# A change to a kernel

A Trainium2 kernel in raw Bass. Each change is traced through the code before it is run; then its result is given, and at the end why.

## The inputs

From the reference program:

~~~python
D_MODEL = 1024
BATCH = 1
SEQ = 1024
DEPTH = 1
GRID_W = 64
CTX_LEN = 256
D_SSD = D_MODEL
SSD_HEADDIM = 64
SSD_HEADS = D_SSD // SSD_HEADDIM
SSD_GROUPS = 4
SSD_HEADS_PER_GROUP = SSD_HEADS // SSD_GROUPS
SSD_STATE = 128
CONV_W = 5
CHUNK = 128
CONV_DIM = D_SSD + 2 * SSD_GROUPS * SSD_STATE
D_FOURIER = D_MODEL // 2
FOURIER_GROUPS = 4
FOURIER_CH = D_FOURIER // FOURIER_GROUPS
D_MIX = D_SSD + D_FOURIER
D_PROJ = D_SSD + CONV_DIM + 2 * SSD_HEADS + D_FOURIER
N_EXPERT_GROUPS = 4
EXPERTS_PER_GROUP = 8
N_EXPERTS = N_EXPERT_GROUPS * EXPERTS_PER_GROUP
TOP_K_INNER = 2
D_EXPERT = D_MODEL // 2
EXPERT_BLOCK = 128
EPS = 1e-6
SSM_WIDTH = D_MODEL // 2
SSM_GROUP_CH = 16
SSM_GROUPS = SSM_WIDTH // SSM_GROUP_CH
SSM_STATE = 64
SGU_WIDTH = D_MODEL // 2
SGU_HEADS = 8
SGU_HEAD_DIM = SGU_WIDTH // SGU_HEADS
SGU_CHUNK = 128
IN_WIDTH = SSM_WIDTH + 2 * SGU_WIDTH
N_GROUPS = 4
N_EXPERTS_2 = N_GROUPS * EXPERTS_PER_GROUP
TOP_K = 2
D_FF_EXPERT = D_MODEL // 2
def setup_inputs(seed=0):
    out = dict(first_inputs(seed))
    for name, value in second_inputs(seed + 1).items():
        if name != "x":
            out[name + "_2"] = value
    return out
def setup_inputs(seed=0):
    import zlib
    import numpy as np
    out = dict(_drawn_inputs(seed))
    spreads = {}
    factors = {}
    for name, (base, spread) in spreads.items():
        noise = np.random.default_rng([zlib.crc32(name.encode()), seed]).standard_normal(out[name].shape)
        drawn = base * np.exp(spread * noise) if base else spread * noise
        out[name] = jnp.asarray(drawn.astype(out[name].dtype))
    for name, factor in factors.items():
        out[name] = (out[name] * factor).astype(out[name].dtype)
    return out
~~~

## The kernel

This version passes the check below. Parts that the changes do not touch are left out, as marked.

~~~python
import math
from contextlib import ExitStack
import concourse.bass as bass
from concourse import mybir
P = 128
D = 1024
SEQ = 1024
T = SEQ // P
J = D // P
N_EXPERTS = 32
# ... lines 11 to 16 stand in the diff
TINY = 1e-37
POOL_DMA_SEMAPHORES = 9
PAD = 4 * SEQ
F32 = mybir.dt.float32
F32R = mybir.dt.float32r
I32 = mybir.dt.int32
U32 = mybir.dt.uint32
ALU = mybir.AluOpType
ACT = mybir.ActivationFunctionType
AX = mybir.AxisListType
def bc(ap, n, axis):
    wide = ap.unsqueeze(axis)
    shape = list(wide.shape)
    shape[axis] = n
    return wide.broadcast_to(shape)
def moe_phase(nc, tag, x_in, mod, norm_w, w_rg, b_rg, w_re, b_re, w_gate, w_up, w_down, yrows, pool_dma, keep):
# ... lines 33 to 36 left out
    NE, NG = w_gate.shape[0], w_re.shape[0]
# ... lines 38 to 42 left out
    with ExitStack() as ctx:
# ... lines 44 to 49 left out
        X, ident = kept("X", [P, T, D]), kept("ident", [P, P])
        gate1, gate2, ss, rstd = (kept(n, [P, T]) for n in ("gate1", "gate2", "ss", "rstd"))
        pos1, pos2 = kept("pos1", [P, T], I32), kept("pos2", [P, T], I32)
        NB = NPAIR + 2
        NHI = NB * PAIR // SB
        WF = J // 2 * NF
        idx_a, idx_b = (sb(n, [P, NB], I32) for n in ("idxa", "idxb"))
        idx_w, first = sb("idxw", [P, NB], I32), sb("first", [P, 1], I32)
# ... lines 58 to 62 left out
        wide.append(w_down.rearrange("e (p c) d -> (e p) (c d)", c=JF))
# ... lines 64 to 67 left out
        with ExitStack() as c2:
            def sb2(name, shape, dt=F32):
                return c2.enter_context(nc.sbuf_tensor(f"{tag}_{name}", shape, dt))
# ... lines 71 to 86 left out
            iota_p = sb2("iota_p", [P, 1])
            tokf = sb2("tokf", [P, T])
            iota_s = sb2("iota_s", [P, NHI])
# ... lines 90 to 110 left out
            cnt = sb2("cnt", [P, NE])
            nbig, nsml = sb2("nbig", [P, NE]), sb2("nsml", [P, NE])
            thr = sb2("thr", [P, NE])
            onese = sb2("onese", [P, NE])
            bend, send = sb2("bend", [P, NE]), sb2("send", [P, NE])
            bst, sst = sb2("bst", [P, NE]), sb2("sst", [P, NE])
            sbase, bbase = sb2("sbase", [P, NE]), sb2("bbase", [P, NE])
            half, npair, over, gain = (sb2(n, [P, 1]) for n in ("half", "npair", "over", "gain"))
            slot = sb2("slot", [P, T, NE])
            place = sb2("place", [P, T, NE])
            pr = sb2("pr", [P, T, NE])
            posf = sb2("posf", [P, T])
            early = sb2("early", [P, NE])
# ... lines 124 to 130 stand in the diff
            ps_l = ps2("ps_l", [P, T, 64])
            ps_q = ps2("ps_q", [P, 2, 512])
            ps_r, ps_c = (ps_q[:, 0, h * T * NE:(h + 1) * T * NE].rearrange("p (t e) -> p t e", e=NE) for h in range(2))
            ps_f = ps_q[:, 1, 0:2 * NB].rearrange("p (c i) -> p c i", c=2)
            ps_e = ps_q[:, 0, 0:NB]
            s_x = [sem(f"x{i}") for i in range(T)]
            s_par = sem("par")
            s_wr, s_br, s_wrc = sem("wr"), sem("br"), sem("wrc")
            s_sh = sem("sh")
            s_const = sem("const")
            s_sq = sem("sq")
            s_var = sem("var")
            s_rstd = sem("rstd")
# ... lines 144 to 159 left out
            with nc.Block() as block:
# ... lines 161 to 182 left out
                def _(pool):
                    nc.gpsimd.iota(iota_e[:, :], [[1, NE]], base=0, channel_multiplier=0,
                                   allow_small_or_imprecise_dtypes=True).then_inc(s_const, 1)
                    nc.gpsimd.iota(iota_p[:, :], [[0, 1]], base=0, channel_multiplier=1,
# ... lines 187 to 189 left out
                    nc.gpsimd.iota(iota_s[:, :], [[1, NHI]], base=0, channel_multiplier=0,
# ... lines 191 to 302 left out
                def _(v):
                    n = [0]
                    def link(ins):
                        n[0] += 1
                        ins.then_inc(s_d, 1)
                        v.wait_ge(s_d, n[0])
# ... lines 309 to 364 left out
                    link(nc.vector.tensor_reduce(sg[:, :], eg[:, :, :], AX.X, ALU.add))
# ... lines 366 to 374 left out
                    link(nc.vector.tensor_scalar(nbig[:, :], cnt[:, :], 1.0 / P, (P - 1.0) / P - 0.5 + 0.5 / P, ALU.mult, ALU.add))
                    link(nc.vector.tensor_scalar(nbig[:, :], nbig[:, :], ROUND, None, ALU.add))
                    link(nc.vector.tensor_scalar(nbig[:, :], nbig[:, :], -ROUND, None, ALU.add))
                    link(nc.vector.scalar_tensor_tensor(out=nbig[:, :], in0=cnt[:, :], scalar=SB + 0.5, in1=nbig[:, :],
                                                        op0=ALU.is_gt, op1=ALU.mult))
                    link(nc.vector.tensor_scalar(nbig[:, 0:1], nbig[:, 0:1], 1.0, None, ALU.max))
                    link(nc.vector.tensor_scalar(thr[:, :], nbig[:, :], float(P), None, ALU.mult))
                    link(nc.vector.tensor_tensor(nsml[:, :], cnt[:, :], thr[:, :], ALU.is_gt))
                    link(nc.vector.memset(nsml[:, 1:2], 1.0))
                    for n_, end, st in ((nbig, bend, bst), (nsml, send, sst)):
                        link(nc.vector.tensor_tensor_scan(end[:, :], onese[:, :], n_[:, :], 0.0, ALU.mult, ALU.add))
                        link(nc.vector.tensor_tensor(st[:, :], end[:, :], n_[:, :], ALU.subtract))
                    n_big, n_sml = bend[:, NE - 1:NE], send[:, NE - 1:NE]
                    v.sem_inc(s_step, 1)
                    link(nc.vector.tensor_tensor(half[:, :], n_big, n_sml, ALU.add))
                    link(nc.vector.tensor_scalar(half[:, :], half[:, :], 0.5, 0.25, ALU.mult, ALU.add))
# ... lines 391 to 397 stand in the diff
                    link(nc.vector.tensor_scalar(sbase[:, :], sbase[:, :], gain[:, 0:1], over[:, 0:1], ALU.mult, ALU.add))
                    link(nc.vector.scalar_tensor_tensor(out=sbase[:, :], in0=sst[:, :], scalar=float(PAIR), in1=sbase[:, :],
                                                        op0=ALU.mult, op1=ALU.add))
                    link(nc.vector.tensor_tensor(sbase[:, :], sbase[:, :], thr[:, :], ALU.subtract))
                    link(nc.vector.tensor_scalar(bbase[:, :], bst[:, :], float(PAIR), None, ALU.mult))
                    v.sem_inc(s_step, 1)
                    link(nc.vector.tensor_tensor(slot[:, :, :], ps_r[:, :, :], Tc[:, :, :], ALU.add))
                    link(nc.vector.tensor_scalar(place[:, :, :], slot[:, :, :], 1.0 / P, 0.5 / P - 0.5, ALU.mult, ALU.add))
                    link(nc.vector.tensor_scalar(place[:, :, :], place[:, :, :], ROUND, None, ALU.add))
                    link(nc.vector.tensor_scalar(place[:, :, :], place[:, :, :], -ROUND, None, ALU.add))
                    link(nc.vector.scalar_tensor_tensor(out=place[:, :, :], in0=place[:, :, :], scalar=float(PAIR - P),
                                                        in1=bc(bbase[:, :], T, 1), op0=ALU.mult, op1=ALU.add))
                    link(nc.vector.tensor_tensor(place[:, :, :], place[:, :, :], bc(sbase[:, :], T, 1), ALU.subtract))
                    link(nc.vector.tensor_tensor(pr[:, :, :], slot[:, :, :], bc(thr[:, :], T, 1), ALU.is_lt))
                    link(nc.vector.tensor_tensor(place[:, :, :], place[:, :, :], pr[:, :, :], ALU.mult))
                    link(nc.vector.tensor_tensor(place[:, :, :], place[:, :, :], bc(sbase[:, :], T, 1), ALU.add))
                    link(nc.vector.tensor_tensor(slot[:, :, :], slot[:, :, :], place[:, :, :], ALU.add))
                    for Mk, pos in ((M1, pos1), (M2, pos2)):
                        link(nc.vector.tensor_tensor(pr[:, :, :], Mk[:, :, :], slot[:, :, :], ALU.mult))
                        link(nc.vector.tensor_reduce(posf[:, :], pr[:, :, :], AX.X, ALU.add))
                        k = 0 if pos is pos1 else 1
                        nc.vector.tensor_copy(pos[:, :], posf[:, :])
                        link(nc.vector.tensor_scalar(ph[:, :], posf[:, :], 1.0 / SB, 0.5 / SB - 0.5, ALU.mult, ALU.add))
                        link(nc.vector.tensor_scalar(ph[:, :], ph[:, :], ROUND, None, ALU.add))
                        link(nc.vector.tensor_scalar(ph[:, :], ph[:, :], -ROUND, None, ALU.add))
                        link(nc.vector.scalar_tensor_tensor(out=pl[:, :], in0=ph[:, :], scalar=-float(SB), in1=posf[:, :],
                                                            op0=ALU.mult, op1=ALU.add))
                        link(nc.vector.tensor_tensor(ol[:, k, :, :], bc(iota_s[:, 0:SB], T, 1), bc(pl[:, :], SB, 2), ALU.is_equal))
# ... lines 426 to 432 stand in the diff
                    link(nc.vector.tensor_scalar(upper[:, :], iota_p[:, :], SB - 0.5, 2.0 * PAD, ALU.is_gt, ALU.add))
                    v.wait_ge(s_ft, 1)
# ... lines 435 to 458 stand in the diff
    return X, ident, gate1, gate2, ss, rstd, pos1, pos2, s_ga
def mixed_moe(nc, tag, mix, mod, norm_w, w_rg, b_rg, w_re, b_re, w_gate, w_up, w_down, final_w, x_out, yrows, pool_dma):
    xr_dram = nc.dram_tensor(f"{tag}_xr", (SEQ, D), F32, kind="Internal").ap()
    blk_dram = nc.dram_tensor(f"{tag}_blk", (1, 4 * NPAIR), I32, kind="Internal").ap()
    out_t = x_out.rearrange("(t p) d -> t p d", p=P)
    xr_t = xr_dram.rearrange("(t p) d -> t p d", p=P)
    NE, NG = w_gate.shape[0], w_re.shape[0]
    EG = NE // NG
    NF = w_gate.shape[2]
# ... lines 468 to 473 stand in the diff
        def sem(name):
            return ctx.enter_context(nc.semaphore(f"{tag}_{name}"))
        X = sb("X", [P, T, D])
        ident = sb("ident", [P, P])
        NB = NPAIR + 2
        NHI = NB * PAIR // SB
        gate1, gate2, ss, rstd = (sb(n, [P, T]) for n in ("gate1", "gate2", "ss", "rstd"))
        pos1, pos2 = sb("pos1", [P, T], I32), sb("pos2", [P, T], I32)
        idx_a, idx_b = (sb(n, [P, NB], I32) for n in ("idxa", "idxb"))
        idx_w, first = sb("idxw", [P, NB], I32), sb("first", [P, 1], I32)
        WF = J // 2 * NF
        RXS = 4
# ... lines 486 to 493 left out
        wide.append(w_down.rearrange("e (p c) d -> (e p) (c d)", c=JF))
# ... lines 495 to 498 left out
        with ExitStack() as c2:
            size = [4 * (D + D // 2 + 12 * WF)]
            def sb2(name, shape, dt=F32):
                size[0] += 4 * math.prod(shape[1:])
                return c2.enter_context(nc.sbuf_tensor(f"{tag}_{name}", shape, dt))
            def ps2(name, shape, dt=F32):
                return c2.enter_context(nc.psum_tensor(f"{tag}_{name}", shape, dt))
            ph, pl = sb2("ph", [P, T]), sb2("pl", [P, T])
            oh, ol = sb2("oh", [P, 2, T, NHI]), sb2("ol", [P, 2, T, SB])
            dg, eg = sb2("dg", [P, T, NG]), sb2("eg", [P, T, NG])
            sg, de, e2, den, posf = (sb2(n, [P, T]) for n in ("sg", "de", "e2", "den", "posf"))
            M2, slot, place, pr = (sb2(n, [P, T, NE]) for n in ("M2", "slot", "place", "pr"))
            nbig, nsml, thr, bend, send, bst, sst, sbase, bbase, early = (
                sb2(n, [P, NE]) for n in ("nbig", "nsml", "thr", "bend", "send", "bst", "sst", "sbase", "bbase", "early"))
# ... lines 513 to 519 stand in the diff
            xs = sb2("xs", [P, RXS, D])
            xT = sb2("xT", [P, J, P])
            srow, shrow = sb2("srow", [P, D]), sb2("shrow", [P, D])
            nrow = X[:, T - 1, :]
            wr = sb2("wr", [P, J, NG + NE])
            wrg, wre = sb2("wrg", [P, J, NG]), sb2("wre", [P, NG, J, EG])
            br = sb2("br", [P, NG + NE])
            SU, ones = sb2("SU", [P, P]), sb2("ones", [P, P])
            iota_e, iota_p = sb2("iota_e", [P, NE]), sb2("iota_p", [P, 1])
            tokf, iota_s = sb2("tokf", [P, T]), sb2("iota_s", [P, NHI])
            nb0, onese = sb2("nb0", [P, NE]), sb2("onese", [P, NE])
            L, LE = sb2("L", [P, T, 8 + NE]), sb2("LE", [P, T, NE])
            mg, igf, me, ief = (sb2(n, [P, T, 8]) for n in ("mg", "igf", "me", "ief"))
# ... lines 533 to 539 left out
            ps_f = acc[:, 1, 0:2 * NB].rearrange("p (c i) -> p c i", c=2)
            ps_e = acc[:, 0, 0:NB]
# ... lines 542 to 551 left out
            with nc.Block() as block:
                @block.sync
                def _(sp):
# ... lines 555 to 564 left out
                    sp.wait_ge(s_d, 2)
                    mix_residual(sp, T - 1)
                    def row_store(t):
                        sp.wait_ge(s_xs, t + 1)
                        sp.dma_start(xr_t[t], xs[:, t % RXS, :]).then_inc(s_sr[t % RXS], 16)
                    for t in range(T - 1):
                        row_store(t)
                    sp.wait_ge(s_mm, LAST)
                    for p in range(6):
                        if p == 1:
                            row_store(T - 1)
                        sp.dma_start(w_b[p][:, :], piece_b(1, p)).then_inc(s_wb[p], 16)
                    for r in range(RXS):
# ... lines 578 to 583 stand in the diff
                                   allow_small_or_imprecise_dtypes=True).then_inc(s_const, 1)
                    nc.gpsimd.iota(tokf[:, :], [[P, T]], base=-PAD, channel_multiplier=1,
                                   allow_small_or_imprecise_dtypes=True).then_inc(s_const, 1)
                    nc.gpsimd.iota(iota_s[:, :], [[1, NHI]], base=0, channel_multiplier=0,
                                   allow_small_or_imprecise_dtypes=True).then_inc(s_const, 1)
                    nc.gpsimd.memset(ones[:, :], 1.0).then_inc(s_const, 1)
                    pool.wait_ge(s_const, 5)
                    nc.gpsimd.affine_select(out=SU[:, :], in_=ones[:, :], compare_op=ALU.is_gt, fill=0.0, base=0,
                                            pattern=[[1, P]], channel_multiplier=-1).then_inc(s_const, 1)
                    nc.gpsimd.affine_select(out=ident[:, :], in_=ones[:, :], compare_op=ALU.is_equal, fill=0.0,
                                            base=0, pattern=[[1, P]], channel_multiplier=-1).then_inc(s_const, 1)
                    pool.wait_ge(s_wr, 32)
                    nc.gpsimd.tensor_copy(wr[:, :, 0:NG], wrg[:, :, :]).then_inc(s_wrc, 1)
# ... lines 597 to 702 left out
                def _(v):
                    n = [0]
                    def link(ins):
                        n[0] += 1
                        ins.then_inc(s_d, 1)
                        v.wait_ge(s_d, n[0])
# ... lines 709 to 773 left out
                    link(nc.vector.scalar_tensor_tensor(out=nbig[:, :], in0=ps_n, scalar=1.0 / P, in1=nb0[:, :], op0=ALU.mult, op1=ALU.add))
                    link(nc.vector.tensor_scalar(nbig[:, :], nbig[:, :], ROUND, None, ALU.add))
                    link(nc.vector.tensor_scalar(nbig[:, :], nbig[:, :], -ROUND, None, ALU.add))
                    link(nc.vector.scalar_tensor_tensor(out=nbig[:, :], in0=ps_n, scalar=SB + 0.5, in1=nbig[:, :],
                                                        op0=ALU.is_gt, op1=ALU.mult))
                    link(nc.vector.tensor_scalar(nbig[:, 0:1], nbig[:, 0:1], 1.0, None, ALU.max))
                    link(nc.vector.tensor_scalar(thr[:, :], nbig[:, :], float(P), None, ALU.mult))
                    link(nc.vector.tensor_tensor(nsml[:, :], ps_n, thr[:, :], ALU.is_gt))
                    link(nc.vector.memset(nsml[:, 1:2], 1.0))
                    for n_, end, st in ((nbig, bend, bst), (nsml, send, sst)):
                        link(nc.vector.tensor_tensor_scan(end[:, :], onese[:, :], n_[:, :], 0.0, ALU.mult, ALU.add))
                        link(nc.vector.tensor_tensor(st[:, :], end[:, :], n_[:, :], ALU.subtract))
                    n_big, n_sml = bend[:, NE - 1:NE], send[:, NE - 1:NE]
                    v.sem_inc(s_step, 1)
                    link(nc.vector.tensor_tensor(half[:, :], n_big, n_sml, ALU.add))
                    link(nc.vector.tensor_scalar(half[:, :], half[:, :], 0.5, 0.25, ALU.mult, ALU.add))
# ... lines 790 to 796 stand in the diff
                    link(nc.vector.tensor_scalar(sbase[:, :], sbase[:, :], gain[:, 0:1], over[:, 0:1], ALU.mult, ALU.add))
                    link(nc.vector.scalar_tensor_tensor(out=sbase[:, :], in0=sst[:, :], scalar=float(PAIR), in1=sbase[:, :],
                                                        op0=ALU.mult, op1=ALU.add))
                    link(nc.vector.tensor_tensor(sbase[:, :], sbase[:, :], thr[:, :], ALU.subtract))
                    link(nc.vector.tensor_scalar(bbase[:, :], bst[:, :], float(PAIR), None, ALU.mult))
                    v.sem_inc(s_step, 1)
                    v.wait_ge(s_rank, 2)
                    link(nc.vector.tensor_scalar(place[:, :, :], ps_r, 1.0 / P, 0.5 / P - 0.5, ALU.mult, ALU.add))
                    link(nc.vector.tensor_scalar(place[:, :, :], place[:, :, :], ROUND, None, ALU.add))
                    link(nc.vector.tensor_scalar(place[:, :, :], place[:, :, :], -ROUND, None, ALU.add))
                    link(nc.vector.scalar_tensor_tensor(out=place[:, :, :], in0=place[:, :, :], scalar=float(PAIR - P),
                                                        in1=bc(bbase[:, :], T, 1), op0=ALU.mult, op1=ALU.add))
                    link(nc.vector.tensor_tensor(place[:, :, :], place[:, :, :], bc(sbase[:, :], T, 1), ALU.subtract))
                    link(nc.vector.tensor_tensor(pr[:, :, :], ps_r, bc(thr[:, :], T, 1), ALU.is_lt))
# ... lines 811 to 813 left out
                    for Mk, pos in ((M1, pos1), (M2, pos2)):
                        link(nc.vector.tensor_tensor(pr[:, :, :], Mk[:, :, :], slot[:, :, :], ALU.mult))
                        link(nc.vector.tensor_reduce(posf[:, :], pr[:, :, :], AX.X, ALU.add))
                        k = 0 if pos is pos1 else 1
                        nc.vector.tensor_copy(pos[:, :], posf[:, :])
                        link(nc.vector.tensor_scalar(ph[:, :], posf[:, :], 1.0 / SB, 0.5 / SB - 0.5, ALU.mult, ALU.add))
                        link(nc.vector.tensor_scalar(ph[:, :], ph[:, :], ROUND, None, ALU.add))
                        link(nc.vector.tensor_scalar(ph[:, :], ph[:, :], -ROUND, None, ALU.add))
                        link(nc.vector.scalar_tensor_tensor(out=pl[:, :], in0=ph[:, :], scalar=-float(SB), in1=posf[:, :],
                                                            op0=ALU.mult, op1=ALU.add))
                        link(nc.vector.tensor_tensor(ol[:, k, :, :], bc(iota_s[:, 0:SB], T, 1), bc(pl[:, :], SB, 2), ALU.is_equal))
                        nc.vector.tensor_tensor(oh[:, k, :, :], bc(iota_s[:, :], T, 1), bc(ph[:, :], NHI, 2), ALU.is_equal)
                        nc.vector.tensor_tensor(ol[:, k, :, :], ol[:, k, :, :], bc(tokf[:, :], SB, 2), ALU.mult).then_inc(s_pos, 1)
                        v.wait_ge(s_pos, k + 1)
                    v.wait_ge(s_eg, 2)
                    link(nc.vector.tensor_reduce(sg[:, :], eg[:, :, :], AX.X, ALU.add))
                    link(nc.vector.scalar_tensor_tensor(out=den[:, :], in0=e2[:, :], scalar=1.0, in1=sg[:, :],
# ... lines 831 to 837 stand in the diff
                    link(nc.vector.tensor_scalar(upper[:, :], iota_p[:, :], SB - 0.5, 2.0 * PAD, ALU.is_gt, ALU.add))
                    v.wait_ge(s_ft, 1)
# ... lines 840 to 863 stand in the diff
        moe_tail(nc, tag, sem, X, x_a, ident, ss, rstd, gate1, gate2, pos1, pos2, yrows, s_ga, final_w, out_t)
def mixed_output(nc, m_dram, w_v, x_rows, gate):
    K, R = D // P, 4
    def alloc(to, tag):
        wh, wl = (to.enter_context(nc.sbuf_tensor(f"{tag}_{n}", [P, K, D], F32R)) for n in ("wh", "wl"))
        mh, ml = (to.enter_context(nc.sbuf_tensor(f"{tag}_{n}", [P, K, SEQ], F32R)) for n in ("mh", "ml"))
        grow = to.enter_context(nc.sbuf_tensor(f"{tag}_grow", [P, D], F32))
        return (wh, wl, mh, ml, grow), 4 * (2 * K * D + 2 * K * SEQ + D)
    def programs(nc, tag, ctx, sem, mixed, ring, X, acc, s_mm, s_y, s_x):
        wh, wl, mh, ml, grow = mixed
        s_raw = [sem(f"raw{r}") for r in range(R)]
        s_hi, s_lo, s_g, s_t = (sem(k) for k in ("hi", "lo", "sg", "st2"))
        units = []
# ... lines 877 to 931 left out
        def sb2(name, shape, dt=F32):
            return c2.enter_context(nc.sbuf_tensor(f"{tag}_{name}", shape, dt))
# ... lines 934 to 963 left out
                def link(ins):
                    n[0] += 1
                    ins.then_inc(s_v, 1)
                    v.wait_ge(s_v, n[0])
# ... lines 968 to 1290 left out
        self.engine, self.semaphore, self.n = engine, semaphore, 0
# ... lines 1292 to 1464 left out
H, G, HD, NS, CW = 16, 4, 64, 128, 5
# ... lines 1466 to 1471 left out
def mixer1_in(nc, x_t, c_t, mod, norm1, w_v, conv_w, conv_b, ssd_norm, dt_bias, a_log, ident, masks, cwb, bT, cT,
# ... lines 1473 to 1476 left out
    NCH, RO = F0 + G, 3
# ... lines 1478 to 1494 left out
    with ExitStack() as ctx:
# ... lines 1496 to 1559 left out
        with nc.Block() as block:
            @block.gpsimd
            def _(pool):
# ... lines 1563 to 1565 left out
                for tile, op, sign in ((ident, ALU.is_equal, 1), (LE_, ALU.is_ge, 1), (GT, ALU.is_gt, -1),
                                       (GE, ALU.is_ge, -1), (LT, ALU.is_gt, 1)):
# ... lines 1568 to 1927 left out
def ssd_scan(nc, masks, ident, xs_dram, b_dram, bT, cT, eend, etot, acs, lnd, a_dram, d_skip, z_dram, y_dram, ssq):
    LE_, GT, GE, LT, ONE = masks
    jobs = []
    for a, b in zip(list(range(T, TT)) + list(range(T)), list(reversed(range(T, TT))) + list(reversed(range(T)))):
# ... lines 1932 to 1935 left out
    for k, i in enumerate(lat):
        if jobs[i][1] in seen:
            close.append(k)
# ... lines 1939 to 2193 left out
def fourier(nc, f_dram, fh, fl, w_four, dft, rot, mod_parts):
    C, NB = G * P, 2
    CB = C // NB
    with ExitStack() as ctx:
# ... lines 2198 to 2203 left out
        used = list(nc.released_uncleared_semaphores)
# ... lines 2205 to 2219 left out
        with nc.Block() as block:
            @block.gpsimd
            def _(pool):
                mod_clear(pool)
                pool.sem_clear(range(min(used), max(used) + 1))
# ... lines 2225 to 2234 left out
            def _(pe):
# ... lines 2236 to 2255 left out
                for g in range(G):
                    pe.wait_ge(s_g, g * NB // G + 1)
# ... lines 2258 to 2281 left out
            def _(v):
# ... lines 2283 to 2289 left out
                def butterflies(n):
                    v.wait_ge(s_ev, 4 * G // NB * (n + 1))
# ... lines 2292 to 2347 left out
def mixer1_out(nc, tag, fh, fl, y_dram, ssq, ncol, w_y, w_f, x_rows, gate, out_rows):
    KY, KF, R, TH, RX = J, G, 4, T // 2, 3
    K = KY + KF
    korder = list(range(KY, K)) + list(range(KY))
    with ExitStack() as ctx:
# ... lines 2353 to 2367 left out
        for k in korder:
            units.append(("w", k, 0))
            if k < KY:
                units.append(("y", k, 0))
# ... lines 2372 to 2643 left out
def mixer2_front(nc, h_t, mod, norm1, w_in, w_gate, b_gate, a_re, a_im, b_re, b_im, c_re, c_im, d_skip, log_step,
                 w_glu, b_glu, ln_g, ln_b, sgu_w, sgu_b, combine, yrows, final_w, ya_dram, yb_dram, gates, area, ahead):
    X, ident, gate1, gate2, ss1, rstd1, pos1, pos2, s_ga = combine
# ... lines 2647 to 2649 left out
    NCH, NB = L0 + M2, G0 + 2
# ... lines 2651 to 2669 left out
    with ExitStack() as ctx:
# ... lines 2671 to 2728 left out
        with ExitStack() as st:
# ... lines 2730 to 2779 left out
            with nc.Block() as block:
                @block.gpsimd
                def _(pool):
# ... lines 2783 to 2793 left out
                    nc.gpsimd.affine_select(out=tril[:, :], in_=ones[:, :], compare_op=ALU.is_ge, fill=0.0, base=0,
# ... lines 2795 to 2797 left out
                    for n in range(NB + 2):
                        low(pool, n)
                @block.sync
                def _(sp):
# ... lines 2802 to 2831 left out
                    for n in range(3, NB + 2):
# ... lines 2833 to 2838 left out
                def _(pe):
# ... lines 2840 to 2912 left out
                    for n in range(2, NB):
# ... lines 2914 to 2926 left out
                def _(act):
# ... lines 2928 to 2980 left out
                    for i, (n, g) in enumerate(order[0:done[NB - 1]]):
# ... lines 2982 to 3170 left out
        with ExitStack() as st:
# ... lines 3172 to 3211 left out
            with nc.Block() as block:
                @block.gpsimd
                def _(pool):
                    for n in range(NB + 2, NCH):
                        low(pool, n)
                @block.sync
                def _(sp):
# ... lines 3219 to 3221 left out
                    for n in range(NB + 2, NB + 7):
# ... lines 3223 to 3230 left out
                    for n in range(NB + 7, NCH):
# ... lines 3232 to 3245 left out
                def _(pe):
# ... lines 3247 to 3286 left out
                    for i, (n, g) in enumerate(order[done[NB - 1]:]):
# ... lines 3288 to 3304 left out
                def _(act):
# ... lines 3306 to 3334 left out
                    for i, (n, g) in enumerate(order[done[NB - 1]:]):
# ... lines 3336 to 3464 left out
                            ahead_low(v, (1, 2, 5).index(k))
def mixer2_phase(nc, h_in, mod, norm1, w_in, w_gate, b_gate, a_re, a_im, b_re, b_im, c_re, c_im, d_skip, log_step,
                 w_glu, b_glu, ln_g, ln_b, sgu_w, sgu_b, w_a, w_b, w_out, combine, keep, yrows, final_w):
    h_t = h_in.rearrange("(t p) d -> t p d", p=P)
    yb_dram = nc.dram_tensor("x2_yb", (P, M2, SEQ), F32, kind="Internal").ap()
    ya_dram = nc.dram_tensor("x2_ya", (P, M2, SEQ), F32, kind="Internal").ap()
    m_dram = nc.dram_tensor("x2_m", (P, D // P, SEQ), F32, kind="Internal").ap()
    gates = nc.dram_tensor("x2_gates", (2, D // P, P, SEQ), F32, kind="Internal").ap()
    with keep, ExitStack() as both:
        area = both.enter_context(nc.sbuf_tensor("x2_area", [P, 2, J, SEQ], F32R))
        ahead = branch_ahead(nc, both, area, combine[0], yb_dram, w_b)
        mixer2_front(nc, h_t, mod, norm1, w_in, w_gate, b_gate, a_re, a_im, b_re, b_im, c_re, c_im, d_skip, log_step,
# ... lines 3477 to 3482 stand in the diff
        @block.gpsimd
        def _(pool):
            pool.sem_clear(range(min(used), max(used) + 1))
def two_blocks(nc, i, out):
    with ExitStack() as ctx:
        pool_dma = [ctx.enter_context(nc.semaphore(f"pool_dma{k}")) for k in range(2 * POOL_DMA_SEMAPHORES)]
        run_blocks(nc, i, out, pool_dma)
def run_blocks(nc, i, out, pool_dma):
    mod1 = nc.dram_tensor("mod1", (2, 6 * D), F32, kind="Internal").ap()
    yrows = nc.dram_tensor("yrows", (NPAIR * PAIR, D), F32, kind="Internal").ap()
    mod2 = nc.dram_tensor("mod2", (1, 6 * D), F32, kind="Internal").ap()
    stage = [nc.dram_tensor(f"stage{k}", (SEQ, D), F32, kind="Internal").ap() for k in range(2)]
    mod_phase(nc, [i["c"][0], i["c_ctx"]], i["w_mod"][0][:, 0:2 * D], i["b_mod"][0][0:2 * D], mod1[:, 0:2 * D])
    mixer1_phase(nc, i["x"][0], i["ctx"][0], mod1, *(i[n][0] for n in (
        "norm1", "w_in", "conv_w", "conv_b", "dt_bias", "a_log", "d_skip", "ssd_norm", "w_four", "w_out")),
        i["dft"], i["rot"], yrows, stage[0],
        (i["c"][0], i["w_mod"][0][:, 2 * D:], i["b_mod"][0][2 * D:], mod1[0:1, 2 * D:]),
        [(i["c_2"][0], i["w_ada_2"][0], i["b_ada_2"][0], mod2)])
    free_semaphores(nc)
    keep = ExitStack()
    combine = moe_phase(nc, "m1", stage[0], mod1[0], *(i[n][0] for n in (
        "norm2", "w_rg", "b_rg", "w_re", "b_re", "w_eg", "w_eu", "w_ed")), yrows, pool_dma[:POOL_DMA_SEMAPHORES], keep)
    free_semaphores(nc)
    mix = mixer2_phase(nc, stage[1], mod2[0], *(i[n + "_2"][0] for n in (
# ... lines 3507 to 3513 stand in the diff
def kernel(**inputs):
    import numpy as _np
    import concourse.bacc as _bacc
    from concourse import mybir as _mybir
    from concourse.bass_utils import run_bass_kernel_spmd as _run
    nc = _bacc.Bacc("TRN2", target_bir_lowering=False, num_devices=1)
    arrays, args = {}, {}
    dft, rot = dft_tables()
    for name, a in list(inputs.items()) + [("dft", dft), ("rot", rot)]:
        a = _np.ascontiguousarray(a)
        arrays[f"in_{name}_dram"] = a
        args[name] = nc.dram_tensor(f"in_{name}_dram", a.shape, _mybir.dt.from_np(a.dtype), kind="ExternalInput").ap()
    out = nc.dram_tensor("out_0_dram", (1, SEQ, D), F32, kind="ExternalOutput").ap()
# ... lines 3527 to 3529 left out
~~~

## The check

Each version is built for the chip and then run in the instruction-level simulator with its race detector on. The run must end, and the outputs must be finite and agree with the reference within bounds. A version can fail by a data race, a semaphore race, a deadlock, NaN or inf, wrong values, a read of memory that it has not written, or a refusal by the build. The simulator fills memory that was never written with NaN and refuses most reads of bytes that still belong to an earlier tile. The race detector takes semaphore waits and drains, with what follows from them, as order. Queue order serves between TensorE's matmuls and transposes, except in the row-tile case below; on another engine it does not order a compute instruction's write after an earlier compute instruction's read, whatever the distance. It also counts as data races, when nothing orders them, two engines on one PSUM bank and 32-partition quadrant, reads included; two matmuls from different row tiles of one tiling mode into one bank and quadrant; and two Pool instructions in which different Q7 cores both read or both write the same 16 partitions, the cores being counted from each operand's start partition. A wait on an engine's compute instruction covers its earlier compute instructions. Most reads of SBUF or PSUM bytes last written under another tensor's name are refused, padding included.

## Change 1, to the kernel above

~~~diff
--- before.py
+++ after.py
@@ -11,6 +11,7 @@
 SB = 64
 PAIR = P + SB
 NPAIR = 32
+MID = 10
 EPS = 1e-6
 NEG = -1e30
 ROUND = 1.5 * 2.0 ** 23
@@ -124,7 +125,8 @@
             later = sb2("later", [P, 1])
             isbig, upper = sb2("isbig", [P, 1]), sb2("upper", [P, 1])
             spread, weight, again = (sb2(n, [P, NB]) for n in ("spread", "weight", "again"))
-            filled = sb2("filled", [P, 1])
+            filled, room, hole, closed, past = (sb2(n, [P, 1]) for n in ("filled", "room", "hole", "closed", "past"))
+            behind, empty = sb2("behind", [P, NE]), sb2("empty", [P, NB])
             idf = sb2("idf", [P, 4])
             ids = sb2("ids", [P, 4], I32)
             ps_t = ps2("ps_t", [P, 2, J, P])
@@ -391,7 +393,15 @@
                     link(nc.vector.tensor_scalar(half[:, :], half[:, :], ROUND, None, ALU.add))
                     link(nc.vector.tensor_scalar(half[:, :], half[:, :], -ROUND, None, ALU.add))
                     link(nc.vector.tensor_tensor(npair[:, :], half[:, :], n_big, ALU.max))
-                    link(nc.vector.tensor_tensor(over[:, :], n_big, npair[:, :], ALU.subtract))
+                    link(nc.vector.tensor_tensor(room[:, :], npair[:, :], n_big, ALU.subtract))
+                    link(nc.vector.tensor_scalar(behind[:, :], bst[:, :], float(MID), None, ALU.is_ge))
+                    link(nc.vector.scalar_tensor_tensor(out=bst[:, :], in0=behind[:, :], scalar=room[:, 0:1], in1=bst[:, :],
+                                                        op0=ALU.mult, op1=ALU.add))
+                    link(nc.vector.tensor_tensor(behind[:, :], behind[:, :], nbig[:, :], ALU.mult))
+                    link(nc.vector.tensor_reduce(hole[:, :], behind[:, :], AX.X, ALU.add))
+                    link(nc.vector.tensor_tensor(hole[:, :], n_big, hole[:, :], ALU.subtract))
+                    link(nc.vector.tensor_tensor(closed[:, :], hole[:, :], room[:, :], ALU.add))
+                    link(nc.vector.tensor_tensor(over[:, :], hole[:, :], npair[:, :], ALU.subtract))
                     link(nc.vector.tensor_scalar(over[:, :], over[:, :], float(PAIR), None, ALU.mult))
                     link(nc.vector.tensor_scalar(gain[:, :], over[:, :], -1.0, float(P), ALU.mult, ALU.add))
                     link(nc.vector.tensor_scalar(sbase[:, :], sst[:, :], npair[:, 0:1], None, ALU.is_lt))
@@ -426,7 +436,12 @@
                         nc.vector.tensor_tensor(oh[:, k, :, :], bc(iota_s[:, :], T, 1), bc(ph[:, :], NHI, 2), ALU.is_equal)
                         nc.vector.tensor_tensor(ol[:, k, :, :], ol[:, k, :, :], bc(tokf[:, :], SB, 2), ALU.mult).then_inc(s_pos, 1)
                         v.wait_ge(s_pos, k + 1)
-                    link(nc.vector.tensor_scalar(early[:, :], bend[:, :], iota_p[:, 0:1], None, ALU.is_le))
+                    link(nc.vector.tensor_scalar(past[:, :], iota_p[:, :], closed[:, 0:1], -1.0, ALU.is_ge, ALU.mult))
+                    link(nc.vector.scalar_tensor_tensor(out=isbig[:, :], in0=iota_p[:, :], scalar=hole[:, 0:1], in1=past[:, :],
+                                                        op0=ALU.is_lt, op1=ALU.subtract))
+                    link(nc.vector.scalar_tensor_tensor(out=past[:, :], in0=past[:, :], scalar=room[:, 0:1], in1=iota_p[:, :],
+                                                        op0=ALU.mult, op1=ALU.add))
+                    link(nc.vector.tensor_scalar(early[:, :], bend[:, :], past[:, 0:1], None, ALU.is_le))
                     link(nc.vector.tensor_reduce(idf[:, 0:1], early[:, :], AX.X, ALU.add))
                     link(nc.vector.tensor_scalar(early[:, :], send[:, :], iota_p[:, 0:1], None, ALU.is_le))
                     link(nc.vector.tensor_reduce(idf[:, 1:2], early[:, :], AX.X, ALU.add))
@@ -435,24 +450,27 @@
                     nc.vector.tensor_scalar(idx_a[:, :], ps_f[:, 0, :], float(PAD), None, ALU.add).then_inc(s_fi, 1)
                     nc.vector.tensor_scalar(idx_b[:, :], ps_f[:, 1, :], 2.0, upper[:, 0:1], ALU.mult, ALU.add).then_inc(s_fi, 1)
                     link(nc.vector.tensor_scalar(later[:, :], iota_p[:, :], npair[:, 0:1], None, ALU.add))
-                    link(nc.vector.tensor_tensor(later[:, :], later[:, :], n_big, ALU.subtract))
+                    link(nc.vector.tensor_tensor(later[:, :], later[:, :], hole[:, :], ALU.subtract))
                     link(nc.vector.tensor_scalar(early[:, :], send[:, :], later[:, 0:1], None, ALU.is_le))
                     link(nc.vector.tensor_reduce(idf[:, 3:4], early[:, :], AX.X, ALU.add))
-                    link(nc.vector.tensor_tensor(isbig[:, :], iota_p[:, :], n_big, ALU.is_lt))
                     link(nc.vector.tensor_tensor(idf[:, 0:1], idf[:, 0:1], idf[:, 3:4], ALU.subtract))
                     link(nc.vector.scalar_tensor_tensor(out=idf[:, 0:1], in0=idf[:, 0:1], scalar=isbig[:, 0:1], in1=idf[:, 3:4],
                                                         op0=ALU.mult, op1=ALU.add))
-                    link(nc.vector.tensor_scalar(idf[:, 0:2], idf[:, 0:2], float(NE - 1), None, ALU.min))
+                    link(nc.vector.tensor_scalar(idf[:, 1:2], idf[:, 1:2], float(NE - 1), None, ALU.min))
                     link(nc.vector.tensor_copy(idf[:, 2:3], npair[:, :]))
                     nc.vector.tensor_copy(ids[:, :], idf[:, :]).then_inc(s_blk, 1)
                     nc.vector.tensor_scalar(spread[:, :], ident[:, 0:NB], idf[:, 0:1], None, ALU.mult).then_inc(s_spread, 1)
                     v.wait_ge(s_we, 1)
                     link(nc.vector.tensor_scalar(weight[:, :], ps_e, float(P), iota_p[:, 0:1], ALU.mult, ALU.add))
                     link(nc.vector.tensor_tensor(again[:, 1:NB], weight[:, 1:NB], weight[:, 0:NB - 1], ALU.is_equal))
-                    link(nc.vector.tensor_scalar(filled[:, :], n_sml, n_big, npair[:, 0:1], ALU.add, ALU.subtract))
-                    link(nc.vector.tensor_tensor(filled[:, :], filled[:, :], n_big, ALU.max))
+                    link(nc.vector.tensor_scalar(filled[:, :], n_sml, npair[:, 0:1], 0.0, ALU.subtract, ALU.max))
+                    link(nc.vector.tensor_tensor(filled[:, :], filled[:, :], hole[:, :], ALU.add))
                     link(nc.vector.scalar_tensor_tensor(out=again[:, 1:NB], in0=iota_s[:, 1:NB], scalar=filled[:, 0:1],
                                                         in1=again[:, 1:NB], op0=ALU.is_ge, op1=ALU.add))
+                    link(nc.vector.scalar_tensor_tensor(out=again[:, 1:NB], in0=iota_s[:, 1:NB], scalar=npair[:, 0:1],
+                                                        in1=again[:, 1:NB], op0=ALU.is_ge, op1=ALU.add))
+                    link(nc.vector.tensor_scalar(empty[:, :], iota_s[:, 0:NB], closed[:, 0:1], None, ALU.is_ge))
+                    link(nc.vector.tensor_tensor(again[:, 1:NB], again[:, 1:NB], empty[:, 1:NB], ALU.subtract))
                     link(nc.vector.scalar_tensor_tensor(out=idx_w[:, 1:NB], in0=again[:, 1:NB], scalar=8.0 * NE * P,
                                                         in1=weight[:, 1:NB], op0=ALU.mult, op1=ALU.add))
         expert_pairs(nc, tag, w_a, w_b, s_wa, s_wb, wide, idx_w, piece_b, NE, NF, xr_dram, xr_half, blk_dram, yrows, ident, s_xb, sem, idx_a, idx_b, x_a, x_b, mod[5 * D:6 * D])
@@ -468,6 +486,7 @@
     JF = NF // P
     s_xb, s_ga, s_wa = pool_dma[0:2], pool_dma[2:6], pool_dma[6:9]
     xr_half = xr_dram.rearrange("s (h d) -> (s h) d", h=2)
+    stale = stale_semaphores(nc)
     with ExitStack() as ctx:
         def sb(name, shape, dt=F32):
             return ctx.enter_context(nc.sbuf_tensor(f"{tag}_{name}", shape, dt))
@@ -513,7 +532,8 @@
             half, npair, over, gain, later, isbig, upper = (
                 sb2(n, [P, 1]) for n in ("half", "npair", "over", "gain", "later", "isbig", "upper"))
             spread, weight, again = (sb2(n, [P, NB]) for n in ("spread", "weight", "again"))
-            filled = sb2("filled", [P, 1])
+            filled, room, hole, closed, past = (sb2(n, [P, 1]) for n in ("filled", "room", "hole", "closed", "past"))
+            behind, empty = sb2("behind", [P, NE]), sb2("empty", [P, NB])
             idf, ids = sb2("idf", [P, 4]), sb2("ids", [P, 4], I32)
             if mixed_bytes > size[0]:
                 sb2("pad", [P, (mixed_bytes - size[0]) // 4])
@@ -578,6 +598,7 @@
                         sp.wait_ge(s_sr[r], 16 * (T // RXS))
                 @block.gpsimd
                 def _(pool):
+                    clear_semaphores(pool, stale)
                     nc.gpsimd.iota(iota_e[:, :], [[1, NE]], base=0, channel_multiplier=0,
                                    allow_small_or_imprecise_dtypes=True).then_inc(s_const, 1)
                     nc.gpsimd.iota(iota_p[:, :], [[0, 1]], base=0, channel_multiplier=1,
@@ -790,7 +811,15 @@
                     link(nc.vector.tensor_scalar(half[:, :], half[:, :], ROUND, None, ALU.add))
                     link(nc.vector.tensor_scalar(half[:, :], half[:, :], -ROUND, None, ALU.add))
                     link(nc.vector.tensor_tensor(npair[:, :], half[:, :], n_big, ALU.max))
-                    link(nc.vector.tensor_tensor(over[:, :], n_big, npair[:, :], ALU.subtract))
+                    link(nc.vector.tensor_tensor(room[:, :], npair[:, :], n_big, ALU.subtract))
+                    link(nc.vector.tensor_scalar(behind[:, :], bst[:, :], float(MID), None, ALU.is_ge))
+                    link(nc.vector.scalar_tensor_tensor(out=bst[:, :], in0=behind[:, :], scalar=room[:, 0:1], in1=bst[:, :],
+                                                        op0=ALU.mult, op1=ALU.add))
+                    link(nc.vector.tensor_tensor(behind[:, :], behind[:, :], nbig[:, :], ALU.mult))
+                    link(nc.vector.tensor_reduce(hole[:, :], behind[:, :], AX.X, ALU.add))
+                    link(nc.vector.tensor_tensor(hole[:, :], n_big, hole[:, :], ALU.subtract))
+                    link(nc.vector.tensor_tensor(closed[:, :], hole[:, :], room[:, :], ALU.add))
+                    link(nc.vector.tensor_tensor(over[:, :], hole[:, :], npair[:, :], ALU.subtract))
                     link(nc.vector.tensor_scalar(over[:, :], over[:, :], float(PAIR), None, ALU.mult))
                     link(nc.vector.tensor_scalar(gain[:, :], over[:, :], -1.0, float(P), ALU.mult, ALU.add))
                     link(nc.vector.tensor_scalar(sbase[:, :], sst[:, :], npair[:, 0:1], None, ALU.is_lt))
@@ -831,7 +860,12 @@
                                                         op0=ALU.add, op1=ALU.mult))
                     link(nc.vector.reciprocal(gate1[:, :], den[:, :]))
                     link(nc.vector.tensor_tensor(gate2[:, :], gate1[:, :], e2[:, :], ALU.mult))
-                    link(nc.vector.tensor_scalar(early[:, :], bend[:, :], iota_p[:, 0:1], None, ALU.is_le))
+                    link(nc.vector.tensor_scalar(past[:, :], iota_p[:, :], closed[:, 0:1], -1.0, ALU.is_ge, ALU.mult))
+                    link(nc.vector.scalar_tensor_tensor(out=isbig[:, :], in0=iota_p[:, :], scalar=hole[:, 0:1], in1=past[:, :],
+                                                        op0=ALU.is_lt, op1=ALU.subtract))
+                    link(nc.vector.scalar_tensor_tensor(out=past[:, :], in0=past[:, :], scalar=room[:, 0:1], in1=iota_p[:, :],
+                                                        op0=ALU.mult, op1=ALU.add))
+                    link(nc.vector.tensor_scalar(early[:, :], bend[:, :], past[:, 0:1], None, ALU.is_le))
                     link(nc.vector.tensor_reduce(idf[:, 0:1], early[:, :], AX.X, ALU.add))
                     link(nc.vector.tensor_scalar(early[:, :], send[:, :], iota_p[:, 0:1], None, ALU.is_le))
                     link(nc.vector.tensor_reduce(idf[:, 1:2], early[:, :], AX.X, ALU.add))
@@ -840,24 +874,27 @@
                     nc.vector.tensor_scalar(idx_a[:, :], ps_f[:, 0, :], float(PAD), None, ALU.add).then_inc(s_fi, 1)
                     nc.vector.tensor_scalar(idx_b[:, :], ps_f[:, 1, :], 2.0, upper[:, 0:1], ALU.mult, ALU.add).then_inc(s_fi, 1)
                     link(nc.vector.tensor_scalar(later[:, :], iota_p[:, :], npair[:, 0:1], None, ALU.add))
-                    link(nc.vector.tensor_tensor(later[:, :], later[:, :], n_big, ALU.subtract))
+                    link(nc.vector.tensor_tensor(later[:, :], later[:, :], hole[:, :], ALU.subtract))
                     link(nc.vector.tensor_scalar(early[:, :], send[:, :], later[:, 0:1], None, ALU.is_le))
                     link(nc.vector.tensor_reduce(idf[:, 3:4], early[:, :], AX.X, ALU.add))
-                    link(nc.vector.tensor_tensor(isbig[:, :], iota_p[:, :], n_big, ALU.is_lt))
                     link(nc.vector.tensor_tensor(idf[:, 0:1], idf[:, 0:1], idf[:, 3:4], ALU.subtract))
                     link(nc.vector.scalar_tensor_tensor(out=idf[:, 0:1], in0=idf[:, 0:1], scalar=isbig[:, 0:1], in1=idf[:, 3:4],
                                                         op0=ALU.mult, op1=ALU.add))
-                    link(nc.vector.tensor_scalar(idf[:, 0:2], idf[:, 0:2], float(NE - 1), None, ALU.min))
+                    link(nc.vector.tensor_scalar(idf[:, 1:2], idf[:, 1:2], float(NE - 1), None, ALU.min))
                     link(nc.vector.tensor_copy(idf[:, 2:3], npair[:, :]))
                     nc.vector.tensor_copy(ids[:, :], idf[:, :]).then_inc(s_blk, 1)
                     nc.vector.tensor_scalar(spread[:, :], ident[:, 0:NB], idf[:, 0:1], None, ALU.mult).then_inc(s_spread, 1)
                     v.wait_ge(s_we, 1)
                     link(nc.vector.tensor_scalar(weight[:, :], ps_e, float(P), iota_p[:, 0:1], ALU.mult, ALU.add))
                     link(nc.vector.tensor_tensor(again[:, 1:NB], weight[:, 1:NB], weight[:, 0:NB - 1], ALU.is_equal))
-                    link(nc.vector.tensor_scalar(filled[:, :], n_sml, n_big, npair[:, 0:1], ALU.add, ALU.subtract))
-                    link(nc.vector.tensor_tensor(filled[:, :], filled[:, :], n_big, ALU.max))
+                    link(nc.vector.tensor_scalar(filled[:, :], n_sml, npair[:, 0:1], 0.0, ALU.subtract, ALU.max))
+                    link(nc.vector.tensor_tensor(filled[:, :], filled[:, :], hole[:, :], ALU.add))
                     link(nc.vector.scalar_tensor_tensor(out=again[:, 1:NB], in0=iota_s[:, 1:NB], scalar=filled[:, 0:1],
                                                         in1=again[:, 1:NB], op0=ALU.is_ge, op1=ALU.add))
+                    link(nc.vector.scalar_tensor_tensor(out=again[:, 1:NB], in0=iota_s[:, 1:NB], scalar=npair[:, 0:1],
+                                                        in1=again[:, 1:NB], op0=ALU.is_ge, op1=ALU.add))
+                    link(nc.vector.tensor_scalar(empty[:, :], iota_s[:, 0:NB], closed[:, 0:1], None, ALU.is_ge))
+                    link(nc.vector.tensor_tensor(again[:, 1:NB], again[:, 1:NB], empty[:, 1:NB], ALU.subtract))
                     link(nc.vector.scalar_tensor_tensor(out=idx_w[:, 1:NB], in0=again[:, 1:NB], scalar=8.0 * NE * P,
                                                         in1=weight[:, 1:NB], op0=ALU.mult, op1=ALU.add))
         expert_pairs(nc, tag, w_a, w_b, s_wa, s_wb, wide, idx_w, piece_b, NE, NF, xr_dram, xr_half, blk_dram, yrows, ident, s_xb, sem, idx_a, idx_b, x_a, x_b, mod[5 * D:6 * D])
@@ -3477,6 +3514,17 @@
                      w_glu, b_glu, ln_g, ln_b, sgu_w, sgu_b, combine, yrows, final_w, ya_dram, yb_dram, gates, area, ahead)
         merge(nc, ya_dram, gates, w_a, w_b, m_dram, ahead, combine[0])
     return mixed_output(nc, m_dram, w_out.rearrange("(m p) n -> p m n", p=P), lambda t: h_t[t], mod[2 * D:3 * D])
+def stale_semaphores(nc):
+    return list(nc.released_uncleared_semaphores)
+def clear_semaphores(pool, numbers):
+    runs = []
+    for n in sorted(numbers):
+        if runs and n == runs[-1][1] + 1:
+            runs[-1][1] = n
+        else:
+            runs.append([n, n])
+    for a, b in runs:
+        pool.sem_clear(range(a, b + 1))
 def free_semaphores(nc):
     used = list(nc.released_uncleared_semaphores)
     with nc.Block() as block:
@@ -3507,7 +3555,6 @@
         "norm1_g", "w_in", "w_gate", "b_gate", "ssm_a_re", "ssm_a_im", "ssm_b_re", "ssm_b_im", "ssm_c_re", "ssm_c_im",
         "ssm_d", "ssm_log_step", "w_glu", "b_glu", "sgu_ln_g", "sgu_ln_b", "sgu_w", "sgu_b", "w_branch_a", "w_branch_b",
         "w_out")), combine, keep, yrows, i["final_norm"])
-    free_semaphores(nc)
     mixed_moe(nc, "m2", mix, mod2[0], *(i[n + "_2"][0] for n in (
         "norm2_g", "w_router_group", "b_router_group", "w_router_expert", "b_router_expert", "w1", "w3", "w2")),
         i["norm_f_g_2"], out[0], yrows, pool_dma[POOL_DMA_SEMAPHORES:])
~~~

### Trace

1. Hunks in order.
- a. Constant `MID = 10`.
- b. `moe_phase`: SBUF `filled, room, hole, closed, past` [128,1], `behind` [128,32], `empty` [128,34].
- c. `moe_phase` VectorE: `room, behind, hole, closed` computed, `bst` rewritten, `over` from `hole`.
- d. `past`, `isbig` computed; `early` compares with `past`.
- e. `later` from `hole`; old `isbig` line removed; the clamp narrows to `idf[:, 1:2]`; `filled`, `again`, `empty` changed.
- f. `mixed_moe`: `stale` list taken at entry.
- g. The tensors of b, counted in `size[0]`.
- h. `clear_semaphores(pool, stale)` opens the Pool program.
- i, j, k. Copies of c, d, e.
- l. Two helpers.
- m. The `free_semaphores(nc)` block before `mixed_moe` is removed.

2. b, g: growth is 4 × 4 + 128 + 136 = 280 bytes per partition. In `mixed_moe`, `sb2` adds it to `size[0]` before the `pad` line, so the pad shrinks by as much.

3. c, i: operands and order. All operands are fp32 SBUF from partition 0, every instruction goes through `link`, and each new name is written before its first read. Is the rewrite of `bst` a race? It follows `v.sem_inc(s_step, 1)`, which releases another engine. That engine's lines are left out. The printed readers of `bst` are `behind` and `bbase`, both on VectorE and linked.

4. c by hand. Take B = `n_big` = 14, S = `n_sml` = 30. `half` = round(22.25) = 22, `npair` = 22, `room` = 8. With one block per big expert, starts are 0..13, and starts 10..13 move to 18..21. `hole` = 14 − 4 = 10, `closed` = 18. Small blocks 22..29 overflow: `over` = (10 − 22) × 192, so `sbase` = s × 192 + `over` = pair s − 12, that is pairs 10..17, exactly the hole. For s < 22, `gain` + `over` = 128, the small part of pair s. An expert that starts at 9 with two blocks stays whole, and `hole` becomes 11. With B ≤ 10, `hole` = B, the old layout. Overflow S − `npair` fits in `room`, since `npair` ≥ (B+S)/2.

5. Experts without big blocks. Their `bst` may shift, but `thr` = 0 makes `pr` zero, and `place` reduces to `sbase`.

6. d, j. `past` = −1 for p ≥ 18. `isbig` = (p<10) + (p≥18). `past` becomes p − 8 for p ≥ 18. p = 0 and p = 9 keep their index, p = 18 gives 10, p = 21 gives 13. p = 10..17 have `isbig` 0 and take `later` = p + 12 = 22..29. The block map agrees with step 4.

7. e, k: does the dropped clamp give an out-of-range expert? `idf[:, 0]` reaches 32 when p ≥ `npair` (`past` ≥ B), or in a hole pair with `later` ≥ S. `weight` is then 4096 + partition, past the (e p) rows. In `again`, for column i, the terms are equal-to-previous + (i ≥ `filled`) + (i ≥ `npair`) − (i ≥ `closed`). `filled` = `hole` + max(S − `npair`, 0) ≤ `closed` ≤ `npair`. Empty hole pairs get at least 1, pairs from `npair` up get at least 1, and live pairs get the equality term alone. So every column with expert 32 already carries the +32768 offset in `idx_w`. Column 0 is expert 0, by the `max` with 1.0 on `nbig[:, 0:1]`. `empty` reads `iota_s[:, 0:34]` within NHI = 34 × 192 / 64 = 102.

8. The same unclamped value also goes into `ids[:, 0]` and `blk_dram`. Their readers in `expert_pairs` are left out. The case occurs when B + S is odd: B = 15, S = 30 gives `npair` 23, `room` 8, overflow 7, one empty pair inside the live range. `piece_b` serves small blocks, whose column 1 keeps its clamp. In the empty pair `idx_w` can equal neither a new load nor a used row, as with the old trailing empty pair at `filled`. One difference: the pair after the empty one compares with expert 32, so it loads its weights afresh, which is right.

9. m: what goes with the removed block. It held only the Pool `sem_clear` and no explicit wait; the block's boundaries also go. The previous block of `merge` still ends before the `mixed_moe` block begins, so every increment and wait on the stale numbers lies in earlier blocks, as it did for the old clear.

10. f, h: can the clear hit a semaphore in use? `stale` is taken before `mixed_moe` allocates any semaphore. It lists numbers that were released and not cleared. The clear is traced inside the block, after the block's semaphores are allocated. Runs are exact: [40,41,42,50] gives `range(40,43)` and `range(50,51)`, so no number between runs is touched, unlike a min-to-max range. The `pool_dma` semaphores are live, not released, so they are not listed. If the allocator handed a listed number to a new semaphore before its clear, the clear would be unordered against the SP and VectorE increments of this block. The list's name and the need for `free_semaphores` show that listed numbers are held back until cleared. `fourier` takes the same list and clears it on Pool within a working block.

11. Semaphore count. The Trainium skill, "Trainium Kernel Development and Optimization", gives 256 semaphores per NeuronCore. Without the block, if listed numbers are held back until cleared, the first semaphores of `mixed_moe` must fit beside everything the mixer2 phase released (front, `branch_ahead`, `merge`) and 18 `pool_dma`. Those allocations are left out, so the total cannot be formed. The first two `free_semaphores` calls remain, so only one phase's leftovers are carried.

12. Reuse after the clear. Numbers cleared in this block may go to `expert_pairs` or `moe_tail`, whose blocks start after this block ends. Whether `programs` allocates inside the block is left out; if it did so after the Pool program was traced, a freed number could be reused unordered. `programs` takes `ctx` and `sem` as arguments, and the call site is not printed. The neighbour of the clear on Pool is the `iota` that increments `s_const`, a new number outside `stale`.

13. Weighing. The routing arithmetic holds on the worked cases, and every new VectorE instruction is linked. No printed line yields a certain fault. Possible ones, by order met: a refusal for semaphore numbers at build, a semaphore race on the clear, an out-of-range expert through `ids[:, 0]`. The riskiest new access is `clear_semaphores(pool, stale)`, closed by `stale = stale_semaphores(nc)` standing before any allocation and by the exact runs. The forecast is a pass, with moderate confidence.

Verdict before the run: it passes the check (chance of passing: 66 in 100).

### Result

The version failed with a semaphore race.

~~~text
SemaphoreRace: SP (I-13282) increments semaphore 219:m2_raw0 from 0 to 16 but is not ordered after Pool (I-13356), which cleared it: on hardware the increment may land before that and be discarded.
~~~

## Trying a fix

The message says that SP's I-13282 raises semaphore 219, `m2_raw0`, from 0 to 16 with nothing ordering it after Pool's I-13356, which cleared 219. `stale` is copied at the entry of `mixed_moe`; then `s_raw` in `programs` takes its numbers, and 219 must have been in that copy, because `clear_semaphores` clears exact runs only. So the allocator did hand out a listed number, the case that step 10 raised and dismissed. Removing `free_semaphores(nc)` and clearing inside the block set it off. A repair must order the clear before every engine's first use. Waits would be needed in PE and Activation programs that are not printed, and omitting 219 could leave an old count. The clearing block, before any allocation, serves all engines.

~~~diff
--- before.py
+++ after.py
@@ -487,5 +487,4 @@
     s_xb, s_ga, s_wa = pool_dma[0:2], pool_dma[2:6], pool_dma[6:9]
     xr_half = xr_dram.rearrange("s (h d) -> (s h) d", h=2)
-    stale = stale_semaphores(nc)
     with ExitStack() as ctx:
         def sb(name, shape, dt=F32):
@@ -599,5 +598,4 @@
                 @block.gpsimd
                 def _(pool):
-                    clear_semaphores(pool, stale)
                     nc.gpsimd.iota(iota_e[:, :], [[1, NE]], base=0, channel_multiplier=0,
                                    allow_small_or_imprecise_dtypes=True).then_inc(s_const, 1)
@@ -3515,15 +3513,4 @@
         merge(nc, ya_dram, gates, w_a, w_b, m_dram, ahead, combine[0])
     return mixed_output(nc, m_dram, w_out.rearrange("(m p) n -> p m n", p=P), lambda t: h_t[t], mod[2 * D:3 * D])
-def stale_semaphores(nc):
-    return list(nc.released_uncleared_semaphores)
-def clear_semaphores(pool, numbers):
-    runs = []
-    for n in sorted(numbers):
-        if runs and n == runs[-1][1] + 1:
-            runs[-1][1] = n
-        else:
-            runs.append([n, n])
-    for a, b in runs:
-        pool.sem_clear(range(a, b + 1))
 def free_semaphores(nc):
     used = list(nc.released_uncleared_semaphores)
@@ -3556,4 +3543,5 @@
         "ssm_d", "ssm_log_step", "w_glu", "b_glu", "sgu_ln_g", "sgu_ln_b", "sgu_w", "sgu_b", "w_branch_a", "w_branch_b",
         "w_out")), combine, keep, yrows, i["final_norm"])
+    free_semaphores(nc)
     mixed_moe(nc, "m2", mix, mod2[0], *(i[n + "_2"][0] for n in (
         "norm2_g", "w_router_group", "b_router_group", "w_router_expert", "b_router_expert", "w1", "w3", "w2")),
~~~

The clear again ends with its own block before `mixed_moe` allocates `m2_raw0` or any engine uses it, as in the passing kernel, so the race closes and the semaphore supply returns to what it was. The new pair layout around `MID` stays in both phases. What may still show is a fault that the stop hid: wrong values, or an expert number of 32 read through `ids[:, 0]` in an empty pair. The worked cases make either unlikely. Chance of passing: 88 in 100.

The patched version passed the check.

The run confirms that a clearing block before the allocations of `mixed_moe` closes the race, and shows no second fault; the patched version was not run on a chip. The patch cures the fault and gives up the folding of the clear into the working block. That `programs` allocates after the copy, and that I-13356 is the clear in `mixed_moe`, rest on left-out lines. What remains of the change is the `MID` layout alone, so this run also tests that layout, on the routing of its own input only.

## Why change 1 failed

The deciding rule comes from the message: an increment that is to count after a clear of its semaphore must be ordered after that clear. The clear carries no signal of its own, and no printed line shows that SP waits for it, or for a later Pool instruction, before it raises 219. Before the change, the clear stood in its own `nc.Block()`, and that block's boundary is likely what protected these increments.

A chip is exposed too. The Trainium skill, "Trainium Architecture — The Big Picture", states that engines run in parallel and synchronise only through semaphores. A clear landing after the 16 would erase it, and a wait on that count would fall short (not run).

The trace in hindsight. Step 10 stated the failure and closed it by assumption: "The list's name and the need for `free_semaphores` show that listed numbers are held back until cleared." No printed line says so. Step 13 took the snapshot "standing before any allocation" as protection, yet that position lets the copy hold numbers allocated afterwards. The `fourier` comparison does not carry over, since it does not show that listed numbers are held back until cleared. The printed code showed a clear with no `then_inc` and no printed SP wait on it.

Step 9 checked only accesses before the clear and missed what the removed block ordered after it. Its statement that "every increment and wait on the stale numbers lies in earlier blocks" is false, since SP increments 219 with no order after the clear, likely in the same block. Step 12 calls `s_const` a new number outside `stale`, which rests on the same unprinted assumption as step 10. Step 12 feared reuse after the Pool program was traced, but I-13282 is numbered below I-13356, so reuse likely came earlier.

The numbers of steps 2 to 8 recount correctly (280 bytes, 102, 32768). The unclamped `idf[:, 0:1]` stays in the patched version, whose pass shows only that it raised no fault in the simulator on that input.

To carry over. When a semaphore clear moves from its own block into a working block, check whether the cleared list was copied before that block's `sem` allocations. If a number can be reissued, each new increment of it must be ordered after the clear, directly or through other engines. Where the printed lines settle neither point, count a race as possible.
